# A change to a kernel

A Trainium2 kernel in Tile. Each change is traced through the code before it is run; then its result is given, and at the end why.

## The inputs

From the reference program:

~~~python
D_MODEL = 1024
BATCH = 1
SEQ = 256
DEPTH = 2
DN_HEADS = 8
DN_DK = 128
DN_DV = 128
DN_CHUNK = 64
CONV_WIDTH = 4
QK_DIM = DN_HEADS * DN_DK
V_DIM = DN_HEADS * DN_DV
N_QKV_DN = 2 * QK_DIM + V_DIM
MOBA_HEADS = 8
MOBA_HD = 64
MOBA_DIM = MOBA_HEADS * MOBA_HD
MOBA_BLOCK = 256
MOBA_TOPK = 3
MOBA_Q_CHUNK = 128
N_BUCKETS = 32
REL_MAX_DIST = 128
N_BRANCH = 2
N_IN = N_QKV_DN + V_DIM + 2 * DN_HEADS + 3 * MOBA_DIM + N_BRANCH * D_MODEL
D_FF = 2816
N_EXPERTS = 8
MOE_TOPK = 2
D_EXPERT = 3584
N_DENSE = (DEPTH + 1) // 2
N_MOE = DEPTH // 2
DEEPNORM_ALPHA = (2 * DEPTH) ** 0.25
DEEPNORM_BETA = (8 * DEPTH) ** -0.25
LN_EPS = 1e-5
RMS_EPS = 1e-6
F32 = jnp.float32
kernel_name = 'hybrid_deltanet_moba_moe_deepnorm'
_drawn_inputs = setup_inputs
def setup_inputs(seed: int = 0) -> dict:
    key = jax.random.key(seed)
    ks = jax.random.split(key, 24)
    def nrm(k, shape, scale):
        return jax.random.normal(k, shape, F32) * scale
    x = nrm(ks[0], (BATCH, SEQ, D_MODEL), 1.0)
    w_in = nrm(ks[1], (DEPTH, D_MODEL, N_IN), D_MODEL ** -0.5)
    conv_w = nrm(ks[2], (DEPTH, CONV_WIDTH, N_QKV_DN), CONV_WIDTH ** -0.5)
    a_log = jnp.log(jax.random.uniform(ks[3], (DEPTH, DN_HEADS), F32, 1.0, 16.0))
    dt = jnp.exp(jax.random.uniform(ks[4], (DEPTH, DN_HEADS), F32, math.log(1e-3), math.log(1e-1)))
    dt_bias = dt + jnp.log(-jnp.expm1(-dt))
    dn_norm_w = 1.0 + nrm(ks[5], (DEPTH, DN_DV), 0.02)
    w_up_a = nrm(ks[6], (DEPTH, V_DIM, D_MODEL), V_DIM ** -0.5)
    w_up_b = nrm(ks[7], (DEPTH, MOBA_DIM, D_MODEL), MOBA_DIM ** -0.5)
    w_o = nrm(ks[8], (DEPTH, D_MODEL, D_MODEL), DEEPNORM_BETA * D_MODEL ** -0.5)
    rel_bias = nrm(ks[9], (MOBA_HEADS, N_BUCKETS), 0.3)
    ln1_g = 1.0 + nrm(ks[10], (DEPTH, D_MODEL), 0.02)
    ln1_b = nrm(ks[11], (DEPTH, D_MODEL), 0.02)
    ln2_g = 1.0 + nrm(ks[12], (DEPTH, D_MODEL), 0.02)
    ln2_b = nrm(ks[13], (DEPTH, D_MODEL), 0.02)
    ffn_w_gate = nrm(ks[14], (N_DENSE, D_MODEL, D_FF), D_MODEL ** -0.5)
    ffn_w_up = nrm(ks[15], (N_DENSE, D_MODEL, D_FF), D_MODEL ** -0.5)
    ffn_w_down = nrm(ks[16], (N_DENSE, D_FF, D_MODEL), DEEPNORM_BETA * D_FF ** -0.5)
    router_w = nrm(ks[17], (N_MOE, D_MODEL, N_EXPERTS), D_MODEL ** -0.5)
    router_b = nrm(ks[18], (N_MOE, N_EXPERTS), 0.01)
    exp_w_gate = nrm(ks[19], (N_MOE, N_EXPERTS, D_MODEL, D_EXPERT), D_MODEL ** -0.5)
    exp_w_up = nrm(ks[20], (N_MOE, N_EXPERTS, D_MODEL, D_EXPERT), D_MODEL ** -0.5)
    exp_w_down = nrm(ks[21], (N_MOE, N_EXPERTS, D_EXPERT, D_MODEL), DEEPNORM_BETA * D_EXPERT ** -0.5)
    return {'x': x, 'w_in': w_in, 'conv_w': conv_w, 'a_log': a_log, 'dt_bias': dt_bias,
            'dn_norm_w': dn_norm_w, 'w_up_a': w_up_a, 'w_up_b': w_up_b, 'w_o': w_o,
            'rel_bias': rel_bias, 'ln1_g': ln1_g, 'ln1_b': ln1_b, 'ln2_g': ln2_g, 'ln2_b': ln2_b,
            'ffn_w_gate': ffn_w_gate, 'ffn_w_up': ffn_w_up, 'ffn_w_down': ffn_w_down,
            'router_w': router_w, 'router_b': router_b, 'exp_w_gate': exp_w_gate,
            'exp_w_up': exp_w_up, 'exp_w_down': exp_w_down}
def setup_inputs(seed=0):
    import zlib
    import numpy as np
    out = dict(_drawn_inputs(seed))
    spreads = {}
    factors = {'dn_norm_w': 5.379, 'rel_bias': 2.886, 'router_b': 4.089}
    for name, (base, spread) in spreads.items():
        noise = np.random.default_rng([zlib.crc32(name.encode()), seed]).standard_normal(out[name].shape)
        drawn = base * np.exp(spread * noise) if base else spread * noise
        out[name] = jnp.asarray(drawn.astype(out[name].dtype))
    for name, factor in factors.items():
        out[name] = (out[name] * factor).astype(out[name].dtype)
    return out
~~~

## The kernel

This version passes the check below. Parts that the changes do not touch are left out, as marked.

~~~python
import math
from collections import deque
from contextlib import ExitStack, nullcontext
import numpy as np
import concourse.bass as bass
import concourse.tile as tile
from concourse import mybir
from concourse._compat import with_exitstack
F32 = mybir.dt.float32
F32R = mybir.dt.float32r
I32 = mybir.dt.int32
AF = mybir.ActivationFunctionType
ALU = mybir.AluOpType
AX = mybir.AxisListType
PSUM = bass.MemoryType.PSUM
DRAM = bass.MemoryType.DRAM
D = 1024
S = 256
DEPTH = 2
H = 8
DFF = 2816
NE = 8
DE = 3584
NB = 32
ALPHA = (2 * DEPTH) ** 0.25
LN_EPS = 1e-5
RMS_EPS = 1e-6
NEG = -1e30
HB = 2048
TAIL = (2, 4, 4, 4, 4)
HEAVY, LIGHT = (0, 2, 4), 64
PLACES = (1, 4, 2, 5, 3, 6, 7, 8)
SCRATCH = 256
MIX_ORDER = "P0 B I0 b0 P1 I1 D0 P2 I2 D1 P3 I3 D2 q0 k0 D3 m0 b2 m1 q1 b1 k1 b3 m2 m3 v0 a0 a1 a2 a3 u0 v1 u1"
MIX_HB = 40
FFN_HB = 2 * (DFF // 256) + DFF // 256
EXP_HB = 2 * (DE // 256) + DE // 256
C_ID, C_TRI, C_IOTA, C_LT, C_SUF, C_MSK, C_L32, C_L64, C_FLIP = 0, 1, 2, 3, 4, 5, 6, 7, 8
NCONST, NKEEP = 9, 4
class Weights:
    def __init__(self, tc, pool, depth):
        self.tc, self.nc, self.pool, self.depth = tc, tc.nc, pool, depth
        self.after = deque()
        self.raw = lambda: pool.tile([128, HB], F32, name="wraw", bufs=2)
        self.rings, self.n = [self.raw], 0
        self.early, self.pieces = deque(), deque()
        self.tail = ()
        self.todo, self.ready = deque(), deque()
    def plan(self, aps):
        self.todo.extend(aps)
    def load(self, parts=1):
# ... lines 52 to 61 left out
        wh = self.pool.tile([128, HB], F32R, name="wh", bufs=3)
        wl = self.pool.tile([128, HB], F32R, name="wl", bufs=3)
        cols = [slice(i, i + step) for i in range(0, HB, step)]
# ... lines 65 to 67 left out
        cols = [slice(i, i + step) for i in range(0, HB, step)]
# ... lines 69 to 75 left out
    def fill(self):
        while self.todo and len(self.ready) < self.depth:
            self.load()
    def get(self, ahead=True):
        if not self.ready:
            self.fill()
        r = self.ready.popleft()
        if ahead:
            self.fill()
        return r
@with_exitstack
def trunk_kernel(ctx: ExitStack, tc: tile.TileContext, a, out, upto=None, dbg=None):
    nc = tc.nc
    pe, act, dve, gp = nc.tensor, nc.scalar, nc.vector, nc.gpsimd
    const = ctx.enter_context(tc.tile_pool(name="const", bufs=1))
    wpool = ctx.enter_context(tc.tile_pool(name="wpool", bufs=3))
    xpool = ctx.enter_context(tc.tile_pool(name="xpool", bufs=1))
    dram = ctx.enter_context(tc.tile_pool(name="dram", bufs=1, space=DRAM))
    W = Weights(tc, wpool, 2)
    psum = ctx.enter_context(tc.tile_pool(name="psum", bufs=1, space=PSUM))
    def bank(t="aux"):
        return psum.tile([128, 512], F32, name=t, tag=t, bufs=1 if t[:2] == "dl" else 2)
    def bank2(t):
        return bank(t).rearrange("p (g n) -> p g n", g=2)
# ... lines 100 to 105 left out
    xh = xpool.tile([128, 2, 8, 128], F32R, name="xh", tag="xh")
    X = {"l": xpool.tile([128, 2, 8, 128], F32R, name="xl", tag="xl")}
    xd = dram.tile([128, 2, D], F32, name="xd")
    act.preload_act_table_set("natural_log_exp_and_others")
    attn = ExitStack()
    mixc = attn.enter_context(tc.tile_pool(name="mixc", bufs=1))
    with tc.tile_pool(name="start", bufs=1) as st:
        xt = st.tile([128, 2, 8, 128], F32, name="xt")
        def x_in(c, k):
            nc.sync.dma_start(xt[:, c, k], a["xT"][:, c, k])
            act.activation(xh[:, c, k], xt[:, c, k], AF.Copy)
            dve.tensor_sub(X["l"][:, c, k], xt[:, c, k], xh[:, c, k])
# ... lines 118 to 124 left out
    def bcast(src, n):
        return bass.AP(tensor=src.tensor, offset=src.offset, ap=[[0, 128], [1, n]])
    cst = const.tile([128, NKEEP, 128], F32, name="cst")
    small = mixc.tile([128, 4, 8], F32, name="small")
    wab = mixc.tile([128, DEPTH, 8, 16], F32, name="wab")
    cst2 = mixc.tile([128, NCONST - NKEEP, 128], F32, name="cst2")
    cw = mixc.tile([128, DEPTH, 24, 4], F32, name="cw")
    dnw = mixc.tile([128, DEPTH], F32, name="dnw")
    id16 = mixc.tile([32, 256], F32, name="id16")
# ... lines 134 to 145 left out
    ident, tri = cst[:, C_ID], cst[:, C_TRI]
    suf_m, msk, l32, l64, flip = [cst2[:, i - NKEEP] for i in (C_SUF, C_MSK, C_L32, C_L64, C_FLIP)]
    ones = const.tile([128, 128], F32, name="ones")
    gp.memset(ones, 1.0)
    zero = const.tile([128, 8], F32R, name="zero")
    act.activation(zero, ones[:, 0:8], AF.Copy, scale=0.0)
    ones_r = mixc.tile([128, 128], F32R, name="ones_r")
    act.activation(ones_r, ones, AF.Copy)
    eps = const.tile([128, 4], F32, name="eps")
    for i, v in enumerate((RMS_EPS, 128.0 * RMS_EPS, LN_EPS, 1.0)):
        gp.memset(eps[:, i:i + 1], v)
    bb = attn.enter_context(tc.tile_pool(name="attn", bufs=1)).tile([128, H, S], F32, name="bb")
    def build_bias(wk, stage):
        oh = wk.tile([128, 384], F32, name="sc")
        nc.scalar.dma_start(oh[0:33, 0:383], a["onehot"])
        rb = wk.tile([33, H], F32, name="rb", bufs=1)
        gp.memset(rb, NEG)
        nc.scalar.dma_start(rb[0:NB, :], a["rbT"])
        pt = bank("mo")
        pe.matmul(pt[0:H, 0:383], rb, oh[0:33, 0:383], start=True, stop=True)
        tv = wk.tile([128, 384], F32, name="ptr")
        act.activation(tv[0:H, 0:383], pt[0:H, 0:383], AF.Copy)
        td = dram.tile([H, 383], F32, name="td")
# ... lines 169 to 175 left out
    def ln_exp_after(ins):
        with tc.issue_after(ins.ins):
            act.preload_act_table_set("natural_log_exp_and_others")
    def mm3(o, lh, ll, rh, rl, first, last):
        pe.matmul(o, lh, rh, start=first, stop=False)
        pe.matmul(o, lh, rl, start=False, stop=False)
        return pe.matmul(o, ll, rh, start=False, stop=last)
    def fm(wh, wl, nk, k0, nk_all, rh, rl, o, g, ncol, whole=True):
        vh = wh.rearrange("p (k n) -> p k n", n=ncol)
        vl = wl.rearrange("p (k n) -> p k n", n=ncol)
        s = slice(g * 128, (g + 1) * 128)
        for k in range(nk):
            mm3(o, vh[:, k, s], vl[:, k, s], rh(k0 + k), rl(k0 + k), whole and k0 + k == 0, whole and k0 + k == nk_all - 1)
    def tm(wh, wl, nk, k0, nk_all, lh, ll, o, n0, ncol, n):
        vh = wh.rearrange("p (k n) -> p k n", n=ncol)
        vl = wl.rearrange("p (k n) -> p k n", n=ncol)
        for k in range(nk):
            last = mm3(o, lh(k0 + k), ll(k0 + k), vh[:, k, n0:n0 + n], vl[:, k, n0:n0 + n],
                       k0 + k == 0, k0 + k == nk_all - 1)
        return last
    def layer_norm(*args, **kw):
        with tc.high_priority():
            return layer_norm_(*args, **kw)
    def layer_norm_(c, r, halves, g, b, wk, nx, pt_new=None, nat=None):
        last = []
        stt = wk.tile([128, 2, 6], F32, name="lnst", bufs=2)
# ... lines 202 to 204 left out
        mv = wk.tile([128, 2], F32, name="lnmv", bufs=2)
        dve.bn_aggr(mv, stt)
        rs = wk.tile([128, 2], F32, name="lnrs", bufs=2)
# ... lines 208 to 231 left out
    zLU = [dram.tile([8, 129, 128], F32, name=f"zLU{i}") for i in range(2)]
    dAT = [dram.tile([4, 129, 128], F32, name=f"dAT{i}") for i in range(2)]
    with tc.tile_pool(name="zero", bufs=1) as zp:
        zt = zp.tile([128, 8, 128], F32, name="zt")
# ... lines 236 to 239 left out
    def mix_layer(l, right):
        with ExitStack() as es:
            keep = es.enter_context(tc.tile_pool(name="keep", bufs=1))
            zs = [keep.tile([128, 2, S], F32, name=f"zs{p}") for p in range(4)]
            mq = [keep.tile([128, 2, S], F32, name=f"mq{p}") for p in range(2)]
            obT = [mq[p // 2][:, p % 2] for p in range(4)]
            sg = {n: keep.tile([128, 4, 2, S], F32, name=f"sg{n}") for n in "ab"}
            with ExitStack() as es1:
                wk = es1.enter_context(tc.tile_pool(name="wkA", bufs=2))
# ... lines 249 to 255 left out
            carry = right.enter_context(tc.tile_pool(name="carry", bufs=1, side="right"))
            es2 = ExitStack()
            wk = es2.enter_context(tc.tile_pool(name="wkB", bufs=2, side="right"))
# ... lines 259 to 261 left out
    def mix_a(l, wk, zs, mq, obT, sg):
        aux = bank
# ... lines 264 to 267 left out
        one = wk.tile([128, 5, 16], F32, name="scal", bufs=1)
        wabs = wk.tile([128, 8, 32], F32R, name="wabs", bufs=1)
        act.activation(wabs[:, :, 0:16], wab[:, l], AF.Copy)
        dve.tensor_sub(wabs[:, :, 16:32], wab[:, l], wabs[:, :, 0:16])
        vb = wk.tile([128, 2, 512], F32, name="vb", bufs=1)
# ... lines 273 to 279 left out
        pt = aux()
# ... lines 281 to 283 left out
        abt = wk.tile([128, 384], F32, name="sc")[0:32, 0:S]
# ... lines 285 to 291 left out
        na = wk.tile([128, 8], F32, name="na", bufs=1)
# ... lines 293 to 307 left out
        dc = wk.tile([128, 24], F32, name="dc", bufs=1)
# ... lines 309 to 311 left out
        def conv(kind, p, acc):
            wh, wl = W.get()
            cp = wk.tile([128, 2, 260], F32, name="cp")
# ... lines 315 to 325 left out
        def col_sums(o, sq):
            sp_ = wk.tile([128, 2, 2, S], F32R, name="sqs", bufs=2)
            act.activation(sp_[:, 0], sq, AF.Copy)
            dve.tensor_sub(sp_[:, 1], sq, sp_[:, 0])
            for i in range(2):
                pe.matmul(o, ones_r, sp_[:, i], start=i == 0, stop=i == 1)
        def project():
            wh, wl = W.get()
            pp = bank2("pm")
            for g2 in range(2):
                fm(wh, wl, 8, 0, 8, xkh, xkl, pp[:, g2], g2, 256)
            return pp
        def heads_pair(p):
            kq = wk.tile([128, 2, 2, S], F32, name="kqr", bufs=1)
            acc = wk.tile([128, 3, 2, S], F32, name="cacc", bufs=2)
# ... lines 341 to 345 left out
            for kind, kqi, sc, ep in ((0, 1, 128.0, 1), (1, 0, 1.0, 0)):
                sq = wk.tile([128, 2, S], F32, name="sq", bufs=2)
# ... lines 348 to 358 left out
            vn = wk.tile([128, 2, 2, 128], F32, name="vnat", bufs=2)
            act.activation(vn, pv, AF.Copy)
            vnat[p] = vn
            at0 = wk.tile([128, 2, 2, S], F32, name="at0", bufs=3)
            at1 = wk.tile([128, 2, 2, 128], F32, name="at1", bufs=3)
            AT0[p], AT1[p] = at0, at1
            for g2 in range(2):
# ... lines 366 to 370 left out
                e = wk.tile([128, 3, 128], F32, name="em")
# ... lines 372 to 390 left out
        def blocks_ap(t, m0):
            src = t[:, :, :]
            return bass.AP(tensor=src.tensor, offset=src.offset + m0 * 129 * 128,
                           ap=[[16 * 129, 32], [128, 16], [1, 16]])
        def base_inverse(p):
            ab_ = wk.tile([32, 16, 16], F32, name="bA", bufs=1)
            nc.scalar.dma_start(ab_, blocks_ap(dAT[p % 2], 0))
            lu = wk.tile([32, 2, 16, 16], F32, name="bLU", bufs=1)
            lb = lu[:, 0]
            tb = wk.tile([32, 15, 16], F32, name="bT", bufs=1)
# ... lines 401 to 410 left out
            t_ = wk.tile([128, 2, 4, 128], F32, name=f"LU{p % 2}", bufs=1)
            nc.scalar.dma_start(t_.rearrange("p l m n -> p (l m) n"), zLU[p % 2][:, 0:128].rearrange("m p n -> p m n"))
            LU[p] = t_
        def delta_pair(p):
# ... lines 415 to 418 left out
            ymt = lambda: wk.tile([128, 4, 128], F32, name=f"ym{q}", bufs=1)
# ... lines 420 to 444 left out
            w01 = wk.tile([128, 2, 2, 128], F32, name=f"w01{q}", bufs=1)
            r1 = wk.tile([128, 2, 128], F32, name=f"r1{q}", bufs=1)
# ... lines 447 to 469 left out
            dve.tensor_mul(zs[p], zs[p], sq)
        def gates(n, *ii):
            for i in ii:
                act.activation(sg[n][:, i], project(), AF.Copy)
        qk = {}
        def moba_qk(which, i):
            pp = project()
            t_ = mq[i] if which == "q" else wk.tile([128, 2, S], F32, name="mbk")
            act.activation(t_, pp, AF.Copy, scale=0.125 if which == "q" else 1.0)
            qk[which, i] = t_
        def moba_group(gi):
            qT, kT = qk["q", gi // 2][:, gi % 2], qk["k", gi // 2][:, gi % 2]
            po = aux("mo")
            for hf in range(2):
# ... lines 484 to 488 left out
                s = wk.tile([128, 384], F32, name="sc")
                dve.tensor_add(s[:, 0:256], pscore[:, 0:256], bb[:, h])
                dve.tensor_add(s[:, 256:384], pscore[:, 256:384], bb[:, h, 128:256])
                st = wk.tile([128, 3, 2], F32, name="sst")
# ... lines 493 to 503 left out
                pt = wk.tile([128, 384], F32, name="ptr")
# ... lines 505 to 510 left out
        def up_a_first(n):
            if n == 0:
                for p in range(2):
                    oa.append(split_oa(wk.tile([128, 2, 2 * S], F32R, name="oas", tag="cacc", bufs=2), zs[p]))
            for _ in range(2):
                o = bank("aux" if n else "pm")
                add_zero(o, True)
                ua.append(o.rearrange("p (g n) -> p g n", g=2))
            up_a(ua, oa, n, 0)
        def up_b(n):
            sgb = sg["b"]
            if n == 0:
                ln_exp_after(act.activation(sgb, sgb, AF.Sigmoid))
                obh = wk.tile([128, 4, S], F32R, name="obh", tag="kqr", bufs=1)
                for p in range(4):
                    if p % 2 == 0:
                        obl = wk.tile([128, 2, S], F32R, name="obl", tag="cp", bufs=2)
# ... lines 528 to 548 left out
    def mix_up(l, wk, zs, sg, ua):
        sga, sgb = sg["a"], sg["b"]
        ln_exp_after(act.activation(sga, sga, AF.Sigmoid))
        oa23 = xpool.tile([128, 2, 2, 2 * S], F32R, name="oa23", tag="xl")
        oa = [split_oa(oa23[:, p - 2], zs[p]) for p in (2, 3)]
        mx = [[wk.tile([128, 2, S], F32R, name=f"mx{i}{j}", bufs=1) for j in "hl"] for i in range(4)]
# ... lines 555 to 566 left out
        return mx
    def split_oa(t_, src):
        src = src.rearrange("p h n -> p (h n)")
        act.activation(t_[:, 0], src, AF.Copy)
        dve.tensor_sub(t_[:, 1], src, t_[:, 0])
        return t_
    def add_zero(o, first):
        pe.matmul(o, zero[:, 0:1].to_broadcast([128, 128]), zero[:, 0:1].to_broadcast([128, 512]),
                  start=first, stop=not first)
    def up_a(ua, oa, n, half):
        wh, wl = W.get()
        for g in range(4):
            fm(wh, wl, 4, 4 * half, 8, lambda k: oa[k % 4 // 2][:, 0, k % 2 * S:(k % 2 + 1) * S],
               lambda k: oa[k % 4 // 2][:, 1, k % 2 * S:(k % 2 + 1) * S], ua[2 * n + g // 2][:, g % 2], g, 512, False)
    def mix_out(l, wk, mx, right):
        if l % 2 == 0:
            X["l"] = xpool.tile([128, 2, 8, 128], F32R, name="xl", tag="xl")
        gb = wk.tile([128, 2, D], F32, name="lngb", bufs=1)
        nc.scalar.dma_start(gb[:, 0], bcast(a["ln1_g"][l], D))
        nc.scalar.dma_start(gb[:, 1], bcast(a["ln1_b"][l], D))
        x = wk.tile([128, 2, D], F32, name="xin", bufs=1)
        nc.scalar.dma_start(x, a["x"] if l == 0 else xd)
        po = [[bank(), bank(f"dl{c}")] for c in range(2)]
        def wo(w, c, n, kh):
            cs = slice(c * 128, (c + 1) * 128)
            return tm(*w, 4, kh * 4, 8, lambda k: mx[k // 2][0][:, k % 2, cs], lambda k: mx[k // 2][1][:, k % 2, cs],
                      po[c][n], 0, 512, 512)
        for kh in range(2):
            w = W.get()
            wo(w, 0, 0, kh)
            wo(w, 1, 0, kh)
        W.pieces.extend([4, 4])
        w0, w1 = W.get(), W.get(False)
        nat, res = None, None
        if l % 2 == 0:
            res = right.tile([128, 2, D], F32, name="res")
        else:
            nat = [right.tile([128, 2, D], F32R, name=f"nat{i}") for i in range(2)]
            nat.append(xpool.tile([128, 2, 8, 128], F32, name="xt32", tag="xh"))
        for c in range(2):
# ... lines 607 to 609 left out
            r = wk.tile([128, D], F32, name="lnr", bufs=2)
            def halves(hf, c=c, r=r):
                dve.scalar_tensor_tensor(r[:, hf * 512:(hf + 1) * 512], x[:, c, hf * 512:(hf + 1) * 512], ALPHA,
                                         po[c][hf], op0=ALU.mult, op1=ALU.add)
            nx = res[:, c] if l % 2 == 0 else x[:, c]
            last = layer_norm(c, r, halves, gb[:, 0], gb[:, 1], wk, nx, lambda: bank("mo"), nat)
            if nat is None:
                W.after.append(last)
                if c == 0:
                    W.fill()
        if nat is not None:
            W.after.extend((last, list(last)))
        if dbg:
            dbg(f"x{l}", res if l % 2 == 0 else x)
        return res if l % 2 == 0 else nat
    def dense(l, x):
        with ExitStack() as es:
            wk = es.enter_context(tc.tile_pool(name="wkF", bufs=2))
            gb = wk.tile([128, 2, D], F32, name="lngb2", bufs=1)
            nc.scalar.dma_start(gb[:, 0], bcast(a["ln2_g"][l], D))
            nc.scalar.dma_start(gb[:, 1], bcast(a["ln2_b"][l], D))
            nb, xl = DFF // 256, X["l"]
            hh = [wk.tile([128, 2, S], F32R, name=f"hh{i}", bufs=1) for i in range(nb)]
            hl = [wk.tile([128, 2, S], F32R, name=f"hl{i}", bufs=1) for i in range(nb)]
            wait = []
            for i in range(nb):
                w = [W.get(), W.get()]
                for c in range(2):
                    cs = slice(c * 128, (c + 1) * 128)
                    pg = bank(("pm", "pm", "aux")[(2 * i + c) % 3])
                    for hb in range(2):
                        tm(*w[hb], 4, hb * 4, 8, lambda k: xh[:, c, k], lambda k: xl[:, c, k], pg, 0, 512, 512)
                    if wait:
                        ffn_act(*wait.pop())
                    wait.append((wk, pg, hh[i][:, :, cs], hl[i][:, :, cs], "mo"))
            last = ffn_act(*wait.pop())
            ln_exp_after(last[0])
            po = [[bank(), bank(f"dl{c}")] for c in range(2)]
            def down(w, i, c):
                cs = slice(c * 128, (c + 1) * 128)
                for n in range(2):
                    tm(*w, 2, 2 * i, 2 * nb, lambda k: hh[k // 2][:, k % 2, cs], lambda k: hl[k // 2][:, k % 2, cs],
                       po[c][n], n * 512, 1024, 512)
            nt = 3
            for i in range(nb - nt):
                w = W.get()
                for c in range(2):
                    down(w, i, c)
            tail = [W.get() for _ in range(nt - 2)]
            W.pieces.extend([4, 4])
            tail += [W.get(), W.get(False)]
            for c in range(2):
                for i in range(nt):
                    down(tail[i], nb - nt + i, c)
                r = wk.tile([128, D], F32, name="lnr", bufs=2)
                def halves(hf, c=c, r=r):
                    dve.scalar_tensor_tensor(r[:, hf * 512:(hf + 1) * 512], x[:, c, hf * 512:(hf + 1) * 512],
                                             ALPHA, po[c][hf], op0=ALU.mult, op1=ALU.add)
                last = layer_norm(c, r, halves, gb[:, 0], gb[:, 1], wk, x[:, c], lambda: bank("mo"))
                W.after.append(last)
                if c == 0:
                    W.fill()
# ... lines 672 to 674 left out
    def ffn_act(wk, pg, dh, dl, t_):
        sg = wk.tile([128, 256], F32, name="sg", bufs=2)
        silu = act.activation(sg, pg[:, 0:256], AF.Silu)
        mul = dve.tensor_mul(sg, sg, pg[:, 256:512])
        pt = bank(t_).rearrange("p (g n) -> p g n", g=4)
        for j in range(2):
            pe.transpose(pt[:, j], sg[:, j * 128:(j + 1) * 128], ident)
        act.activation(dh, pt[:, 0:2], AF.Copy)
        dve.tensor_sub(dl, pt[:, 0:2], dh)
        return silu, mul
    def moe(l, nat):
        with ExitStack() as es:
            wk = es.enter_context(tc.tile_pool(name="wkE", bufs=1))
            more = [wk.tile([128, HB], F32, name="wraw2", bufs=6) for _ in range(6)]
            raw_at = lambda p, t, n=1: p.tile([128, HB], F32, name=t + "r", tag=t, bufs=n)
            W.early.append(raw_at(xpool, "xl"))
            W.early.extend(raw_at(wk, "hb", 4) for i in range(4))
            W.early.extend(more)
            flag = wk.tile([128, 1], I32, name="flag")
            spg = wk.tile([128, 8, 8], F32, name="spg")
            srt = wk.tile([128, 8, 8], F32, name="srt")
            idx = wk.tile([128, 8], I32, name="idx")
            raw2 = lambda: wk.tile([128, HB], F32, name="wraw2", bufs=6)
            router(l, nat[2], wk, spg, srt, idx, flag)
            _, order = nc.values_load_multi_w_load_instructions(
                idx[0:1, 1:8], engines=[mybir.EngineType.SP], min_val=1, max_val=NE - 1)
            def sources(first):
                for e in range(NE):
                    for i in range(EXP_HB):
                        if e == 0 and i >= first:
                            yield a["w_exp"][0, i]
                        elif e:
                            yield a["w_exp"][bass.ds(order[e - 1], 1), i].rearrange("o p n -> (o p) n")
            W.plan(sources(EXP_HB))
            nath, natl = nat[:2]
            wy = es.enter_context(tc.tile_pool(name="wkY", bufs=1))
            y = wy.tile([128, 2, D], F32, name="y")
            W.early.append(y.rearrange("p c n -> p (c n)"))
            def run(base, W, tag):
                with ExitStack() as e1:
                    w1 = e1.enter_context(tc.tile_pool(name="wkX" + tag, bufs=1))
# ... lines 716 to 718 left out
                    ys = experts(l, base, w1, nath, natl, spg, srt,
                                 lambda t, sh: wk.tile(sh, F32R, name=t, tag=t, bufs=4), y, W)
                last = finish(l, ys, W, raw_at(xpool, "xl").rearrange("p (c n) -> p c n", c=2), wk)
                if not base:
                    with tc.issue_after(last.ins):
                        for i, p in enumerate(ys):
                            act.activation(y[:, i // 2, i % 2 * 512:(i % 2 + 1) * 512], p, AF.Copy)
            run(0, W, "")
# ... lines 727 to 731 left out
    def finish(l, ys, W, gb, wk):
# ... lines 733 to 735 left out
        for c in range(2):
            with tc.high_priority() if c == 0 else nullcontext():
                stt = wk.tile([128, 2, 6], F32, name="lnst", bufs=2)
                for hf in range(2):
                    dve.bn_stats(stt[:, hf], ys[2 * c + hf])
                mv = wk.tile([128, 4], F32, name="lnmv", bufs=2)
                dve.bn_aggr(mv[:, 0:2], stt)
                act.activation(mv[:, 2:3], mv[:, 1:2], AF.Ln, bias=eps[:, 2:3])
                act.activation(mv[:, 3:4], mv[:, 2:3], AF.Exp, scale=-0.5)
                if c == 0:
                    nm = wk.tile([128, 1], F32, name="nm", bufs=1)
                    gp.tensor_scalar(nm, mv[:, 0:1], mv[:, 3:4], -1.0, op0=ALU.mult, op1=ALU.mult)
                for hf in (1, 0):
                    s = slice(hf * 512, (hf + 1) * 512)
                    z = r[:, c, s]
                    if c == 0 and hf == 1:
                        fin = act.activation(z, ys[1], AF.Identity, bias=nm[:, 0:1], scale=mv[:, 3:4])
                        gp.tensor_mul(z, z, gb[:, 0, s])
                        gp.tensor_add(z, z, gb[:, 1, s])
                    else:
                        dve.scalar_tensor_tensor(z, ys[2 * c + hf], mv[:, 0:1], gb[:, 0, s],
                                                 op0=ALU.subtract, op1=ALU.mult)
                        dve.scalar_tensor_tensor(z, z, mv[:, 3:4], gb[:, 1, s], op0=ALU.mult, op1=ALU.add)
                    nc.sync.dma_start(out[c * 128:(c + 1) * 128, s], z)
        return fin
    def router(l, xt, wk, spg, srt, idx, flag):
        sel, pos, gate = (spg[:, 2 * i:2 * i + 2] for i in range(3))
        rw = wk.tile([128, 8, 8], F32, name="rw", bufs=1)
        nc.scalar.dma_start(rw, a["router_w"])
        rbias = wk.tile([128, 8], F32, name="rbias", bufs=1)
        nc.scalar.dma_start(rbias, bcast(a["router_b"], 8))
        lt = cst[:, C_LT, 0:64].rearrange("p (e f) -> p e f", e=8)
        lg = wk.tile([128, 2, 8], F32, name="lg", bufs=1)
        pr = bank("pm")
        pp = bank("pm")
        for c in range(2):
# ... lines 772 to 774 left out
            cmp = wk.tile([128, 8, 8], F32, name="cmp", bufs=2)
            cm2 = wk.tile([128, 8, 8], F32, name="cm2", bufs=2)
# ... lines 777 to 782 left out
            rank = wk.tile([128, 8], F32, name="rank", bufs=2)
# ... lines 784 to 787 left out
            if c:
                pe.matmul(o, ones, sel[:, 0], start=False, stop=True)
            last = dve.tensor_copy(pos[:, c], o)
        with tc.issue_after(last.ins):
            for c in range(2):
                mx = wk.tile([128, 2], F32, name="mx", bufs=2)
# ... lines 794 to 802 left out
            key = wk.tile([128, 8], F32, name="key", bufs=1)
# ... lines 804 to 807 left out
            cmp = wk.tile([128, 8, 8], F32, name="cmp", bufs=2)
            cm2 = wk.tile([128, 8, 8], F32, name="cm2", bufs=2)
# ... lines 810 to 815 left out
            rank = wk.tile([128, 8], F32, name="rank", bufs=2)
# ... lines 817 to 820 left out
            for r in (slice(4, 8), slice(0, 4)):
                big = wk.tile([128, 4, 8, 8], F32, name="big", bufs=1)
# ... lines 823 to 826 left out
            top = wk.tile([128, 2], F32, name="top", bufs=1)
            dve.tensor_reduce(top[:, 0:1], srt[:, 6, 0:HEAVY[-1] + 1:2], axis=AX.X, op=ALU.max)
            dve.tensor_scalar(top[:, 1:2], srt[:, 6, 1:2], 128.0 - LIGHT, top[:, 0:1],
                              op0=ALU.add, op1=ALU.max)
            dve.tensor_copy(flag, top[:, 1:2])
    def experts(l, base, wk, nath, natl, spg, srt, hblock, y, W):
        groups = [(0,), (1, 2), (3, 4), (5, 6), (7,)]
        first, last_of = {g[0]: g for g in groups}, {g[-1]: i for i, g in enumerate(groups)}
        light = lambda e: not base and e not in HEAVY
        cols = lambda e: [(spg if e == 0 else srt)[:, 2 * i:2 * i + 2] for i in range(3)]
        hot = wk.tile([128, 2, 2, 2, 128], F32R, name="hot")
        PT, slot = {}, {e: g.index(e) for g in groups for e in g}
        P = lambda e: hot[:, 0, :, slot[e]]
        gs = wk.tile([128, NE], F32, name="gs")
        idr = wk.tile([128, 128], F32R, name="idr")
        act.activation(idr, ident, AF.Copy)
        iot = cst[:, C_IOTA]
        if base:
            iots = wk.tile([128, 2, 128], F32, name="iotb")
            dve.tensor_scalar(iots[:, 0], iot, float(base), None, op0=ALU.add)
            dve.tensor_scalar(iots[:, 1], iot, float(LIGHT), None, op0=ALU.add)
            iota = lambda e: iots[:, int(e not in HEAVY)]
        else:
            iotl = wk.tile([128, 2, LIGHT], F32, name="iotl")
            dve.tensor_copy(iotl, iot[:, None, 0:LIGHT].to_broadcast([128, 2, LIGHT]))
            iota = lambda e: iotl.rearrange("p a n -> p (a n)") if light(e) else iot
            fold = wk.tile([128, LIGHT], F32, name="fold")
            dve.tensor_add(fold, ident[:, 0:LIGHT], ident[:, LIGHT:])
        def onehot(g):
            for c in range(2):
                for e in g:
                    sel, pos, _ = cols(e)
                    last = dve.tensor_scalar(P(e)[:, c], iota(e), pos[:, c, e:e + 1], sel[:, c, e:e + 1],
                                             op0=ALU.is_equal, op1=ALU.mult)
            return last
        def onehot_t(g):
            pt = bank("mo")
            pgs = bank("mo")
            for i, e in enumerate(g):
                for c in range(2):
                    o = (i * 2 + c) * 128
                    pe.matmul(pt[:, o:o + 128], P(e)[:, c], idr, start=True, stop=True)
                    pe.matmul(pgs[:, i:i + 1], P(e)[:, c].bitcast(F32), cols(e)[2][:, c, e:e + 1],
                              start=c == 0, stop=c == 1)
            n = len(g)
            pt_ = hot[:, 1].rearrange("p c e n -> p (c e) n").rearrange("p (e c) n -> p e c n", e=2)
            act.activation(pt_[:, 0:n], pt[:, 0:n * 256].rearrange("p (e c n) -> p e c n", e=n, c=2), AF.Copy)
            for i, e in enumerate(g):
                PT[e] = pt_[:, i]
            dve.tensor_copy(gs[:, g[0]:g[0] + n], pgs[:, 0:n])
        XG = {}
        def gather(g):
            n = len(g)
            for e in g:
                t = [wk.tile([128, 8, 128], F32R, name="xgh", bufs=2)]
                XG[e] = t if light(e) else t + [wk.tile([128, 8, 128], F32R, name="xgl", bufs=2)]
            for k2 in range(4):
                for part, nat in ((0, nath), (1, natl)):
                    pt = bank("aux" if g[0] == 0 and part else "mo")
                    pt = pt[:, 0:n * 256].rearrange("p (k e n) -> p k e n", k=2, e=n)
                    for kk in range(2):
                        k = 2 * k2 + kk
                        for c in range(2):
                            pe.matmul(pt[:, kk], nat[:, c, k * 128:(k + 1) * 128], hot[:, 0, c, 0:n],
                                      start=c == 0, stop=c == 1)
                    for i, e in enumerate(g):
                        s = slice(part * LIGHT, (part + 1) * LIGHT) if light(e) else slice(0, 128)
                        dst = XG[e][0 if light(e) else part][:, 2 * k2:2 * k2 + 2, s]
                        if part == 0:
                            act.activation(dst, pt[:, :, i, s], AF.Copy)
                        else:
                            last = dve.tensor_copy(dst, pt[:, :, i, s])
            return last
        if not base:
            W.early.append(wk.tile([128, HB], F32, name="ohlr", tag="ohl"))
        if W.after:
            W.after[-1].append(onehot(groups[0]))
            W.after.append([gather(groups[0])])
        else:
            onehot(groups[0])
            gather(groups[0])
        nb = DE // 256
        hb4, hb8 = [], []
        def hidden(pg, e):
            if light(e):
                i = len(hb8) % 8
                hb8.append(hb8[-1] if i else hblock("hb", [128, 8, 2, 128]))
                ht = hb8[-1][:, i]
                hts.append(ht)
                return light_act(pg, ht)
            i = len(hb4) % 4
            hb4.append(hb4[-1] if i else hblock("hb", [128, 4, 2, 256]))
            ht = [hb4[-1][:, i, j].rearrange("p (a n) -> p a n", a=2) for j in range(2)]
            hts.append(ht)
            return ffn_act(wk, pg, ht[0], ht[1], "dl1")
        def light_act(pg, ht):
            ev = wk.tile([128, 4, 128], F32, name="sg", bufs=2)
            act.activation(ev, pg.rearrange("p (j n) -> p j n", j=4), AF.Copy)
            pt = bank("dl1")[:, 0:4 * LIGHT].rearrange("p (j n) -> p j n", j=4)
            for j in range(4):
                pe.matmul(pt[:, j], ev[:, j], fold, start=True, stop=True)
            sg = ev[:, 0].rearrange("p (a n) -> p a n", a=2)
            silu = act.activation(sg, pt[:, 0:2], AF.Silu)
            mul = dve.tensor_mul(sg, sg, pt[:, 2:4])
            act.activation(ht[:, :, 0:LIGHT], sg, AF.Copy)
            dve.tensor_sub(ht[:, :, LIGHT:], sg, ht[:, :, 0:LIGHT])
            return silu, mul
        def tml(w, nk, k0, nk_all, st, o, n0, ncol):
            v = [t.rearrange("p (k n) -> p k n", n=ncol) for t in w]
            for k in range(nk):
                for i in range(2):
                    pe.matmul(o, st(k0 + k), v[i][:, k, n0:n0 + 512], start=k0 + k == i == 0,
                              stop=k0 + k == nk_all - 1 and i == 1)
        for e in range(NE):
            xg = XG.pop(e)
            hts, pgs = [], []
            for i in range(nb):
                pg = bank(("pm", "pm", "dl0")[(e * nb + i) % 3])
                for hb in range(2):
                    if light(e):
                        tml(W.get(), 4, hb * 4, 8, lambda k: xg[0][:, k], pg, 0, 512)
                    else:
                        tm(*W.get(), 4, hb * 4, 8, lambda k: xg[0][:, k], lambda k: xg[1][:, k], pg, 0, 512, 512)
                if i:
                    silu = hidden(pgs[i - 1], e)
                pgs.append(pg)
                if e in first and i == 2:
                    onehot_t(first[e])
                if e == base == 0 and i == nb - 2:
                    assert not W.early
                    gp.tensor_add(y, nath.bitcast(F32), natl.bitcast(F32))
                    act.activation(y, y, AF.Copy, scale=ALPHA)
                if e in last_of and e < NE - 1 and i == 3:
                    with tc.issue_after(silu[1].ins):
                        onehot(groups[last_of[e] + 1])
            silu = hidden(pgs[-1], e)
            if e == NE - 1:
                ln_exp_after(silu[0])
            if e in last_of and e < NE - 1:
                gather(groups[last_of[e] + 1])
            if e == NE - 1:
                ys = [bank(t) for t in ("mo", "mo", "pm", "pm")]
                for i, p in enumerate(ys):
                    pe.matmul(p, ident, y[:, i // 2, i % 2 * 512:(i % 2 + 1) * 512], start=True, stop=False)
            po = [bank() for n in range(2)]
            for i in range(nb):
                w = W.get()
                for n in range(2):
                    if light(e):
                        tml(w, 2, 2 * i, 2 * nb, lambda k: hts[k // 2][:, k % 2], po[n], n * 512, 1024)
                    else:
                        tm(*w, 2, 2 * i, 2 * nb, lambda k: hts[k // 2][0][:, k % 2], lambda k: hts[k // 2][1][:, k % 2],
                           po[n], n * 512, 1024, 512)
            ohl = wk.tile([128, 2, 2, 512], F32R, name="ohl", tag="ohl")
            oh, ol = ohl[:, 0], ohl[:, 1]
            for n in range(2):
                act.activation(oh[:, n], po[n], AF.Copy, scale=gs[:, e:e + 1])
                dve.scalar_tensor_tensor(ol[:, n], po[n], gs[:, e:e + 1], oh[:, n].bitcast(F32),
                                         op0=ALU.mult, op1=ALU.subtract)
            for c in range(2):
                for n in range(2):
                    pt = ys[2 * c + n] if e == NE - 1 else bank("mo")
                    pe.matmul(pt, PT[e][:, c], oh[:, n], start=e < NE - 1, stop=False)
                    pe.matmul(pt, PT[e][:, c], ol[:, n], start=False, stop=True)
                    if e < NE - 1:
                        yc = y[:, c, n * 512:(n + 1) * 512]
                        dve.tensor_add(yc, yc, pt)
        return ys
    for l in range(DEPTH):
        with ExitStack() as right:
            carry = mix_layer(l, right)
            if l == DEPTH - 1 or upto in ("a", "mix"):
                attn.close()
            if upto in ("a", "mix"):
# ... lines 1001 to 1008 left out
def _buckets():
    n = np.maximum(255 - np.arange(383), 0)
    nf = np.maximum(n, 1).astype(np.float32)
    large = 16 + (np.log(nf / np.float32(16)) / np.float32(math.log(128 / 16)) * np.float32(16)).astype(np.int32)
    return np.where(n < 16, n, np.minimum(large, NB - 1))
def _constants():
# ... lines 1015 to 1028 left out
    c[:, C_LT, 0:64] = (e[None, :] < e[:, None]).reshape(1, 64)
    oh = np.zeros((33, 383), np.float32)
    b = _buckets()
    m = np.arange(383)
    oh[b[:256], m[:256]] = 1.0
    oh[32, 256:] = 1.0
    id16 = np.broadcast_to(np.eye(16, dtype=np.float32).reshape(1, 256), (32, 256)).copy()
    return c, oh, id16
def _kblock(w, c0, n, k0=0, nk=8):
    return w[k0 * 128:(k0 + nk) * 128, c0:c0 + n].reshape(nk, 128, n).transpose(1, 0, 2).reshape(128, nk * n)
def layout(inputs):
    g = {k: np.asarray(v) for k, v in inputs.items()}
    c, oh, id16 = _constants()
    mix = np.empty((DEPTH, MIX_HB, 128, HB), np.float32)
    wab = np.empty((DEPTH, 128, 8, 16), np.float32)
    Q, K, V, Z, AB = 0, 1024, 2048, 3072, 4096
    MQ, MK, MV, GA, GB = 4112, 4624, 5136, 5648, 6672
    for l in range(DEPTH):
# ... lines 1047 to 1050 left out
        for st in MIX_ORDER.split():
            i = int(st[1:] or 0)
            if st[0] in "uv":
                seq.append(_kblock(g["w_up_" + "ab"[st[0] == "v"]][l], 512 * i, 512, 0, 4))
            seq.extend(_kblock(w, o + 256 * i, 256) for o in at.get(st[0], ()))
        seq.extend(_kblock(g["w_up_a"][l], 512 * n, 512, 4, 4) for n in range(2))
        seq.extend(_kblock(g["w_o"][l], 512 * n, 512, 4 * h, 4) for n in range(2) for h in range(2))
        assert len(seq) == MIX_HB
        for i, b in enumerate(seq):
            mix[l, i] = b
    def ffn(wg, wu, wd, dst):
        nb = wg.shape[1] // 256
        v = dst[:2 * nb].reshape(nb, 2, 128, 4, 2, 256)
        v[:, :, :, :, 0] = wg.reshape(2, 4, 128, nb, 256).transpose(3, 0, 2, 1, 4)
        v[:, :, :, :, 1] = wu.reshape(2, 4, 128, nb, 256).transpose(3, 0, 2, 1, 4)
        dst[2 * nb:] = wd.reshape(nb, 2, 128, 1024).transpose(0, 2, 1, 3).reshape(nb, 128, HB)
    wf = np.empty((FFN_HB, 128, HB), np.float32)
    ffn(g["ffn_w_gate"][0], g["ffn_w_up"][0], g["ffn_w_down"][0], wf)
    we = np.empty((NE, EXP_HB, 128, HB), np.float32)
    for e in range(NE):
        ffn(g["exp_w_gate"][0, e], g["exp_w_up"][0, e], g["exp_w_down"][0, e], we[e])
    x = g["x"][0]
    return {
        "xT": np.ascontiguousarray(x.T.reshape(8, 128, 2, 128).transpose(1, 2, 0, 3)),
        "x": np.ascontiguousarray(x.reshape(2, 128, D).transpose(1, 0, 2)),
        "w_mix": mix, "w_ab": wab, "w_ffn": wf, "w_exp": we, "consts": c, "onehot": oh, "id16": id16,
        "conv": np.ascontiguousarray(g["conv_w"].reshape(DEPTH, 4, 24, 128).transpose(3, 0, 2, 1)),
        "dnw": np.ascontiguousarray(g["dn_norm_w"].T),
# ... lines 1079 to 1083 left out
def kernel(**inputs):
# ... lines 1085 to 1089 left out
    for name, arr in layout(inputs).items():
        arr = np.ascontiguousarray(arr)
        arrays[f"in_{name}"] = arr
        aps[name] = nc.dram_tensor(f"in_{name}", arr.shape, mybir.dt.from_np(arr.dtype), kind="ExternalInput").ap()
    out = nc.dram_tensor("out_0_dram", (S, D), F32, kind="ExternalOutput").ap()
# ... lines 1095 to 1099 left out
~~~

## The check

Each version is built for the chip and then run in the instruction-level simulator with its race detector on. The run must end, and the outputs must be finite and agree with the reference within bounds. A version can fail by a data race, a semaphore race, a deadlock, NaN or inf, wrong values, a read of memory that it has not written, or a refusal by the build. The simulator fills memory that was never written with NaN and refuses most reads of bytes that still belong to an earlier tile. Tile gives a tile its slot at its first write; tiles of one tag take their slots in the order in which the code first writes them, while other ready work may be reordered; a deadlock over slots is found when the kernel is built.

## Change 1, to the kernel above

~~~diff
--- before.py
+++ after.py
@@ -676,7 +676,7 @@
         sg = wk.tile([128, 256], F32, name="sg", bufs=2)
         silu = act.activation(sg, pg[:, 0:256], AF.Silu)
         mul = dve.tensor_mul(sg, sg, pg[:, 256:512])
-        pt = bank(t_).rearrange("p (g n) -> p g n", g=4)
+        pt = (bank(t_) if isinstance(t_, str) else t_).rearrange("p (g n) -> p g n", g=4)
         for j in range(2):
             pe.transpose(pt[:, j], sg[:, j * 128:(j + 1) * 128], ident)
         act.activation(dh, pt[:, 0:2], AF.Copy)
@@ -859,31 +859,36 @@
                     last = dve.tensor_scalar(P(e)[:, c], iota(e), pos[:, c, e:e + 1], sel[:, c, e:e + 1],
                                              op0=ALU.is_equal, op1=ALU.mult)
             return last
+        def gates(g):
+            n, pgs = len(g), aux[0]
+            for i, e in enumerate(g):
+                for c in range(2):
+                    pe.matmul(pgs[:, i:i + 1], P(e)[:, c].bitcast(F32), cols(e)[2][:, c, e:e + 1],
+                              start=c == 0, stop=c == 1)
+            dve.tensor_copy(gs[:, g[0]:g[0] + n], pgs[:, 0:n])
         def onehot_t(g):
-            pt = bank("mo")
-            pgs = bank("mo")
+            n, pt = len(g), aux[0]
             for i, e in enumerate(g):
                 for c in range(2):
                     o = (i * 2 + c) * 128
                     pe.matmul(pt[:, o:o + 128], P(e)[:, c], idr, start=True, stop=True)
-                    pe.matmul(pgs[:, i:i + 1], P(e)[:, c].bitcast(F32), cols(e)[2][:, c, e:e + 1],
-                              start=c == 0, stop=c == 1)
-            n = len(g)
             pt_ = hot[:, 1].rearrange("p c e n -> p (c e) n").rearrange("p (e c) n -> p e c n", e=2)
             act.activation(pt_[:, 0:n], pt[:, 0:n * 256].rearrange("p (e c n) -> p e c n", e=n, c=2), AF.Copy)
             for i, e in enumerate(g):
                 PT[e] = pt_[:, i]
-            dve.tensor_copy(gs[:, g[0]:g[0] + n], pgs[:, 0:n])
         XG = {}
-        def gather(g):
-            n = len(g)
+        ys = [bank(t) for t in ("aux", "aux", "dl0", "dl1")]
+        pgb, aux = [bank("pm"), bank("pm"), bank("mo")], [bank("mo")]
+        def gather(g, free):
+            n, turn = len(g), 0
             for e in g:
                 t = [wk.tile([128, 8, 128], F32R, name="xgh", bufs=2)]
                 XG[e] = t if light(e) else t + [wk.tile([128, 8, 128], F32R, name="xgl", bufs=2)]
             for k2 in range(4):
                 for part, nat in ((0, nath), (1, natl)):
-                    pt = bank("aux" if g[0] == 0 and part else "mo")
-                    pt = pt[:, 0:n * 256].rearrange("p (k e n) -> p k e n", k=2, e=n)
+                    pt = free[turn % len(free)][:, 0:n * 256]
+                    turn += 1
+                    pt = pt.rearrange("p (k e n) -> p k e n", k=2, e=n)
                     for kk in range(2):
                         k = 2 * k2 + kk
                         for c in range(2):
@@ -892,8 +897,8 @@
                     for i, e in enumerate(g):
                         s = slice(part * LIGHT, (part + 1) * LIGHT) if light(e) else slice(0, 128)
                         dst = XG[e][0 if light(e) else part][:, 2 * k2:2 * k2 + 2, s]
-                        if part == 0:
-                            act.activation(dst, pt[:, :, i, s], AF.Copy)
+                        if part == 0 or g[0]:
+                            last = act.activation(dst, pt[:, :, i, s], AF.Copy)
                         else:
                             last = dve.tensor_copy(dst, pt[:, :, i, s])
             return last
@@ -901,35 +906,38 @@
             W.early.append(wk.tile([128, HB], F32, name="ohlr", tag="ohl"))
         if W.after:
             W.after[-1].append(onehot(groups[0]))
-            W.after.append([gather(groups[0])])
+            W.after.append([gather(groups[0], pgb + aux)])
         else:
             onehot(groups[0])
-            gather(groups[0])
+            gather(groups[0], pgb + aux)
         nb = DE // 256
         hb4, hb8 = [], []
-        def hidden(pg, e):
+        def hidden(pg, e, i):
             if light(e):
-                i = len(hb8) % 8
-                hb8.append(hb8[-1] if i else hblock("hb", [128, 8, 2, 128]))
-                ht = hb8[-1][:, i]
-                hts.append(ht)
-                return light_act(pg, ht)
+                return light_act(pg, i)
             i = len(hb4) % 4
             hb4.append(hb4[-1] if i else hblock("hb", [128, 4, 2, 256]))
             ht = [hb4[-1][:, i, j].rearrange("p (a n) -> p a n", a=2) for j in range(2)]
             hts.append(ht)
-            return ffn_act(wk, pg, ht[0], ht[1], "dl1")
-        def light_act(pg, ht):
+            return ffn_act(wk, pg, ht[0], ht[1], aux[0])
+        def light_act(pg, i):
+            if i % 2 == 0:
+                j = len(hb8) % 4
+                hb8.append(hb8[-1] if j else hblock("hb", [128, 4, 2, 2, 128]))
+                hts.extend(hb8[-1][:, j, b] for b in range(2))
             ev = wk.tile([128, 4, 128], F32, name="sg", bufs=2)
-            act.activation(ev, pg.rearrange("p (j n) -> p j n", j=4), AF.Copy)
-            pt = bank("dl1")[:, 0:4 * LIGHT].rearrange("p (j n) -> p j n", j=4)
+            last = act.activation(ev, pg.rearrange("p (j n) -> p j n", j=4), AF.Copy)
+            pt = aux[0].rearrange("p (b j n) -> p b j n", b=2, j=4)
             for j in range(4):
-                pe.matmul(pt[:, j], ev[:, j], fold, start=True, stop=True)
-            sg = ev[:, 0].rearrange("p (a n) -> p a n", a=2)
-            silu = act.activation(sg, pt[:, 0:2], AF.Silu)
-            mul = dve.tensor_mul(sg, sg, pt[:, 2:4])
-            act.activation(ht[:, :, 0:LIGHT], sg, AF.Copy)
-            dve.tensor_sub(ht[:, :, LIGHT:], sg, ht[:, :, 0:LIGHT])
+                pe.matmul(pt[:, i % 2, j], ev[:, j], fold, start=True, stop=True)
+            if i % 2 == 0:
+                return last, last
+            ht = hb8[-1][:, (len(hb8) - 1) % 4]
+            sg = ev[:, 0:2].rearrange("p b (a n) -> p b a n", a=2)
+            silu = act.activation(sg, pt[:, :, 0:2], AF.Silu)
+            mul = dve.tensor_mul(sg, sg, pt[:, :, 2:4])
+            act.activation(ht[:, :, :, 0:LIGHT], sg, AF.Copy)
+            dve.tensor_sub(ht[:, :, :, LIGHT:], sg, ht[:, :, :, 0:LIGHT])
             return silu, mul
         def tml(w, nk, k0, nk_all, st, o, n0, ncol):
             v = [t.rearrange("p (k n) -> p k n", n=ncol) for t in w]
@@ -941,34 +949,36 @@
             xg = XG.pop(e)
             hts, pgs = [], []
             for i in range(nb):
-                pg = bank(("pm", "pm", "dl0")[(e * nb + i) % 3])
+                pg = pgb[i % 3]
                 for hb in range(2):
                     if light(e):
                         tml(W.get(), 4, hb * 4, 8, lambda k: xg[0][:, k], pg, 0, 512)
                     else:
                         tm(*W.get(), 4, hb * 4, 8, lambda k: xg[0][:, k], lambda k: xg[1][:, k], pg, 0, 512, 512)
                 if i:
-                    silu = hidden(pgs[i - 1], e)
+                    silu = hidden(pgs[i - 1], e, i - 1)
                 pgs.append(pg)
                 if e in first and i == 2:
+                    gates(first[e])
+                if e in first and i == 4:
                     onehot_t(first[e])
                 if e == base == 0 and i == nb - 2:
                     assert not W.early
                     gp.tensor_add(y, nath.bitcast(F32), natl.bitcast(F32))
                     act.activation(y, y, AF.Copy, scale=ALPHA)
-                if e in last_of and e < NE - 1 and i == 3:
+                if e in last_of and e < NE - 1 and i == 6:
                     with tc.issue_after(silu[1].ins):
                         onehot(groups[last_of[e] + 1])
-            silu = hidden(pgs[-1], e)
+            silu = hidden(pgs[-1], e, nb - 1)
             if e == NE - 1:
                 ln_exp_after(silu[0])
+            x_, po = pgb[(nb - 1) % 3], [pgb[nb % 3], pgb[(nb + 1) % 3]]
+            pgb = [x_] + po
             if e in last_of and e < NE - 1:
-                gather(groups[last_of[e] + 1])
+                gather(groups[last_of[e] + 1], aux + [x_])
             if e == NE - 1:
-                ys = [bank(t) for t in ("mo", "mo", "pm", "pm")]
                 for i, p in enumerate(ys):
-                    pe.matmul(p, ident, y[:, i // 2, i % 2 * 512:(i % 2 + 1) * 512], start=True, stop=False)
-            po = [bank() for n in range(2)]
+                    pe.matmul(p, ident, y[:, i // 2, i % 2 * 512:(i % 2 + 1) * 512], start=False, stop=False)
             for i in range(nb):
                 w = W.get()
                 for n in range(2):
@@ -985,12 +995,9 @@
                                          op0=ALU.mult, op1=ALU.subtract)
             for c in range(2):
                 for n in range(2):
-                    pt = ys[2 * c + n] if e == NE - 1 else bank("mo")
-                    pe.matmul(pt, PT[e][:, c], oh[:, n], start=e < NE - 1, stop=False)
-                    pe.matmul(pt, PT[e][:, c], ol[:, n], start=False, stop=True)
-                    if e < NE - 1:
-                        yc = y[:, c, n * 512:(n + 1) * 512]
-                        dve.tensor_add(yc, yc, pt)
+                    pt = ys[2 * c + n]
+                    pe.matmul(pt, PT[e][:, c], oh[:, n], start=e == 0, stop=False)
+                    pe.matmul(pt, PT[e][:, c], ol[:, n], start=False, stop=e == NE - 1)
         return ys
     for l in range(DEPTH):
         with ExitStack() as right:
~~~

### Trace

1. The hunks, in order.
- `ffn_act` accepts a bank object as well as a tag.
- `onehot_t` splits: `gates` computes the `pgs` columns, `onehot_t` the transposes, both in `aux[0]`.
- `ys` becomes four banks named at the start (`aux`, `aux`, `dl0`, `dl1`); `pgb` holds `pm`, `pm`, `mo`; `aux` holds one `mo`.
- `gather(g, free)` rotates over given banks; later groups evacuate on ScalarE only.
- `hidden` takes `i`; `light_act` works in pairs, with `hb` shape [128,4,2,2,128].
- Calls move to i == 2, 4 and 6; `pgb` rotates per expert; `po` comes from it.
- Expert outputs accumulate in `ys` over all eight experts; the `y` additions go.

2. Do the banks fit? `bank` gives two slots to `aux`, `mo` and `pm`, one to each `dl` tag. The new code holds 2 + 1 + 1 for `ys`, 2 + 1 for `pgb`, 1 for `aux`: eight banks, the whole PSUM. A further `bank(...)` inside `experts`, first written while these banks hold all the slots of its tag, could wait for ever. The new body has none: `ffn_act` receives `aux[0]`, `light_act` uses `aux[0]`, `gather` uses `free`, `po` uses `pgb`. Nothing asks for a ninth.

3. Do slots come in a workable order? First writes in the first gather run turn 0 to 7: `pm`, `pm`, `mo`, `mo`, then repeat. That matches tag order, and all eight turns have code. The router's `pr` and `pp` hold `pm` until their readers end; those are traced before the gather, and the printed `issue_after(last.ins)` points backwards. `ys` is first written after expert 0's down projection; older `aux`/`dl` users are `mix_out`'s `po`, read in its `halves`. Router lines are partly left out, but none printed depends on the gather. No cycle shows.

4. Projection rotation. nb = 3584/256 = 14. i = 0 writes `pgb[0]`, i = 1 `pgb[1]` and then block 0 is evacuated, i = 2 `pgb[2]`, i = 3 returns to `pgb[0]` after `hidden(pgs[0])` was traced at i = 1. At i = 13 the bank is `pgb[1]`. After the loop `x_ = pgb[1]`, `po = [pgb[2], pgb[0]]`. The last reads of those two were for blocks 11 and 12, traced at i = 12 and 13. `x_` is read by `hidden(pgs[-1], e, 13)`, traced before the gather writes it. The next expert has `[x_] + po`; its i = 1 overwrites the first `po` bank after the ACT and DVE reads of `po`. Tile puts the write after those reads, being the same tile.

5. Light pairing. Block 0: `i % 2 == 0`, j = 0, a new `hb` tile, two `hts` entries; the fold matmuls fill columns 0 to 255 of `aux[0]`, and the function returns early. Block 1: columns 256 to 511, then Silu reads `pt[:, :, 0:2]`, shape [128,2,2,64]; `sg` is `ev[:, 0:2]`, 256 floats split alike. The DVE product reads up-columns 2:4 of both blocks. DVE takes just one PSUM input there. Its output is overlaid on the gate values in SBUF, element for element.
Blocks 12 and 13 form the seventh pair, so none is left over per expert. `(len(hb8) - 1) % 4` equals j because `len` grew once since. Expert 1 ends at 7 pairs; the next light expert has j = 3 and stays in the same tile, as eight single blocks per tile did before. Bytes: 4·2·2·128 = 2048 floats, unchanged.

6. Does `start=True` on block 1's matmuls harm block 0's result? The Trainium skill's PSUM page states that `first_mm` clears bits over the bank, not data. Block 0's columns are complete and never added to again, so its values survive.

7. Does anything land in `aux[0]` between an even and an odd block? At i = 2 `hidden(..., 1)` has closed pair 0, then `gates` writes columns 0 to n-1, and DVE copies them to `gs`. At i = 3 block 2 begins. At i = 4 block 3 has just closed pair 1, then `onehot_t` writes up to 512 columns and ScalarE copies them. The gather follows block 13. At all three places the half-filled state is closed, by the parity of `i - 1`.

8. In `gates`, each column accumulates c = 0 and c = 1 back to back before the next column's start. Column 1's start clears column 0's bit after that sum is complete. The sum is intact.

9. Are `hot` and `PT` live at the right times? Expert 0: `gates` at 2, `onehot_t` at 4, next `onehot` at 6, which overwrites `hot[:, 0]` after both reads. Group (1, 2): both at e = 1; the new onehot comes at e = 2, i = 6. The output matmuls use `hot[:, 1]`, rewritten only in the next group at i = 4, after the earlier combine in code. `silu[1]` at i = 6 belongs to block 5, odd, hence the DVE product in light experts also; the early-return pair is not used there. The final `silu[0]` is block 13's Silu.

10. `gather` return value: for group 0, part 1 still goes to DVE, so `last` is a DVE copy as before. For other groups ScalarE reads PSUM and writes SBUF, legal, and the result is unused. `last` is bound in every path.

11. Long accumulation. e = 0: `oh` with start=True writes all 512 columns and 128 partitions of each `ys` bank, then `ol` adds. e = 1 to 6 add. e = 7: the `ident` matmuls with `start=False` add `y`, then `PT` adds. Does any other matmul clear those bits? `pgb` and `aux` are other physical banks, and a start clears one bank only. The four `ys` tiles lie in separate banks. Bits stay set from e = 0, so nothing is overwritten.

12. Is the sum right? Before, `y` = ALPHA·x plus experts 0 to 6, then went through `ident`. Now `y` = ALPHA·x only, and the experts are already in `ys`. Base 0 sets `y` at i = 12 of expert 0, before the read at e = 7. After `run(0)`, `y` is copied from `ys`, the full sum; a further base run starts its `ys` afresh at e = 0 and adds this `y` at the end. That holds each term once. `run` and the lines after it are partly left out; the printed parts agree.

13. Handover of `ys`: `finish` and the `y` copy read it, after which a later run's banks of the same tags may take the slots. In those four banks nothing reads during the accumulation, so no partial sum is seen.

14. Operand shapes: `ht[:, :, :, 0:LIGHT]` has three free dims whose outer two merge at stride 128 (256 = 2·128); `sg` merges too. `P(e)[:, c].bitcast(F32)` against F32 gates is unchanged. The `isinstance` test leaves the dense path's string `"mo"` working. No SBUF growth.

15. Weighing: no fault was found. The riskiest new access is the half-filled `aux[0]` kept between even and odd light blocks while `gates`, `onehot_t` and `gather` share it; the `i == 2` and `i == 4` placements, after `hidden(pgs[i - 1], e, i - 1)` with odd index, close it. Next is eight-bank occupancy, closed by the absence of further `bank` calls in `experts`. The unseen `finish`, `run` and router lines leave some doubt. The forecast is that the version passes.

Verdict before the run: it passes the check (chance of passing: 84 in 100).

### Result

The version passed the check. It also gave the right result on a Trainium2 chip.

## Why change 1 passed

A near version was refused by the build:

~~~text
ValueError: Not enough space for pool "wkX" with 35.28125 kb per partition, max_allocated=0 in MemoryType.SB. There was 33.71875 kb per partition left
  Pool allocated at kernel.py:715
  line 1103, in kernel: trunk_kernel(tc, aps, out)
~~~

From that version to this one:

~~~diff
--- before.py
+++ after.py
@@ -934,5 +934,5 @@
                 return last, last
             ht = hb8[-1][:, (len(hb8) - 1) % 4]
-            sg = wk.tile([128, 2, 2, LIGHT], F32, name="sgl", bufs=2)
+            sg = ev[:, 0:2].rearrange("p b (a n) -> p b a n", a=2)
             silu = act.activation(sg, pt[:, :, 0:2], AF.Silu)
             mul = dve.tensor_mul(sg, sg, pt[:, :, 2:4])
~~~

Space decides this case, as the message and the code show. The paired `light_act` must hold both blocks' gate values, and the passing version takes no new tile for them: `sg = ev[:, 0:2].rearrange("p b (a n) -> p b a n", a=2)` overlays 256 floats of `ev`. The last readers of the overlaid `ev[:, 0:2]` are the `fold` matmuls of j = 0 and 1, whose results Silu needs, so the overlay destroys nothing.

The near version wrote `wk.tile([128, 2, 2, LIGHT], F32, name="sgl", bufs=2)`. That is 2·2·64·4 = 1024 bytes, in two slots 2 KiB per partition, in the pool "wkX". The message asks for 35.28125 kb with 33.71875 left, 1.5625 too much. Without `sgl` the need is 33.28125, which fits with 0.4375 to spare.

The values depend on `aux[0]`, half filled after each even light block. `gates` at `i == 2` and `onehot_t` at `i == 4` follow `hidden(pgs[i - 1], e, i - 1)` for blocks 1 and 3, which close their pairs. Block 13 closes the last pair before `gather`. The Trainium skill's PSUM page says that a start clears bits, not data, so block 0's finished columns survive block 1's matmuls.

The trace in hindsight. The forecast was right. Steps 5 to 7 decided the values: pairing, the start flag, and the parity at the shared bank. Steps 2, 4 and 11 hold on recount: eight banks, `x_ = pgb[1]`, and one start per `ys` bank at e == 0. Step 14 closed the space risk with "No SBUF growth", which is true (the `hb` tile stays at 2048 floats and `sg` reuses `ev`), but it did not see how little room "wkX" had; that total cannot be formed from the printed lines. Steps 3 and 12 rested partly on left-out lines of `router` and `run`. The result settles the doubts about those lines and about `finish` only for the paths that the run took. The chip result also bears out the accumulation in `ys` across eight experts.

To carry over. When a change makes a helper process two blocks at once, check whether its doubled scratch is a new tile times `bufs` or a view of a tile whose readers are done. Check also that every other user of the half-filled PSUM bank comes after an odd block.
